# A change to a kernel

A Trainium2 kernel in raw Bass. Each change is traced through the code before it is run; then its result is given, and at the end why.

## The inputs

From the reference program:

~~~python
D_MODEL = 1024
BATCH = 1
SEQ = 256
DEPTH = 2
GRID_W = 64
CTX_LEN = 256
N_MIXERS = 3
N_MOD = 9
D_FF = 2816
MACARON_W = 0.5
NORM_EPS = 1e-6
NEG_INF = -1e9
DA_HEADS = 8
DA_HEAD_DIM = 64
DA_Q_BLOCK = 128
ROPE_BASE = 10000.0
ROPE_PAIRS = DA_HEAD_DIM // 4
NA_HEADS = 16
NA_HEAD_DIM = D_MODEL // NA_HEADS
NA_ROWS = 8
NA_COLS = 16
RW_HEAD = 64
RW_HEADS = D_MODEL // RW_HEAD
RW_DECAY_LORA = 64
RW_AAA_LORA = 64
RW_GATE_LORA = 160
RW_LN_EPS = 64e-5
RMS_EPS = 1e-6
Q_BLOCK = 128
MLA_HEADS = 4
MLA_NOPE = 64
MLA_ROPE = 32
MLA_V = 64
MLA_Q_LORA = 256
MLA_KV_LORA = 128
MLA_WIDTH = MLA_HEADS * MLA_V
ROPE_THETA = 10000.0
GDN_HEADS = 4
GDN_DK = 128
GDN_DV = 128
GDN_CONV = 4
GDN_CHUNK = 64
GDN_WIDTH = GDN_HEADS * GDN_DV
MOBA_HEADS = 4
MOBA_DH = 64
MOBA_BLOCK = 256
MOBA_TOPK = 3
MOBA_WIDTH = MOBA_HEADS * MOBA_DH
T5_BUCKETS = 32
T5_MAX_DIST = 2048
MIX_WIDTH = MLA_WIDTH + GDN_WIDTH + MOBA_WIDTH
IN_COLS = sum(IN_SIZES)
_drawn_inputs = setup_inputs
def setup_inputs(seed=0):
    out = dict(first_inputs(seed))
    for name, value in second_inputs(seed + 1).items():
        if name != "x":
            out[name + "_2"] = value
    return out
def setup_inputs(seed=0):
    import zlib
    import numpy as np
    out = dict(_drawn_inputs(seed))
    spreads = {}
    factors = {'da_subln_g': 3.15,
     'na_rpb': 5.884,
     'norm_w_2': 6.126,
     'mla_q_norm_2': 8.0,
     'mla_kv_norm_2': 8.0,
     'gdn_norm_w_2': 8.0,
     't5_table_2': 3.663,
     'final_norm_w_2': 2.808}
    for name, (base, spread) in spreads.items():
        noise = np.random.default_rng([zlib.crc32(name.encode()), seed]).standard_normal(out[name].shape)
        drawn = base * np.exp(spread * noise) if base else spread * noise
        out[name] = __import__('jax').numpy.asarray(drawn.astype(out[name].dtype))
    for name, factor in factors.items():
        out[name] = (out[name] * factor).astype(out[name].dtype)
    return out
~~~

## The kernel

This version passes the check below. Parts that the changes do not touch are left out, as marked.

~~~python
from contextlib import ExitStack, contextmanager
import numpy as np
import concourse.bass as bass
from concourse import mybir
F32 = mybir.dt.float32
F32R = mybir.dt.float32r
ALU = mybir.AluOpType
ACT = mybir.ActivationFunctionType
AX = mybir.AxisListType
P = 128
D = 1024
DC = D // P
# ... lines 13 to 20 left out
SLOT = DC * 256
# ... lines 22 to 113 left out
    def up(self, k=1):
        self.n += k
        return self.now()
# ... lines 117 to 122 left out
    def take(self):
        bank = self.first + self.n % self.count
        free = self.n // self.count
        if self.turn is not None:
            free = self.turn + free
        return bank, self.up(), free
# ... lines 129 to 131 left out
        before = [t.n for t, _ in tallies]
# ... lines 133 to 144 left out
def build(nc, A, out, const, tab_dram, rows_dram):
    with ExitStack() as ctx:
        def sb(name, shape):
            return ctx.enter_context(nc.sbuf_tensor(name, shape, F32))
        def sem(name):
            return ctx.enter_context(nc.semaphore(name))
        banks = ctx.enter_context(nc.psum_tensor("banks", [P, 8, 512], F32))
        psum = [banks[:, b, :] for b in range(8)]
        hT = sb("hT", [P, DC, T])
        with nc.sbuf_tensor("scratch", [P, 2 * DC * T], F32) as scratch:
            pass
        uR = ctx.enter_context(nc.sbuf_tensor("uR", [P, 2, DC, T], F32R))
        with nc.sbuf_tensor("gR", [P, 2, F0, T], F32R) as gR:
# ... lines 158 to 161 left out
        wh = ctx.enter_context(nc.sbuf_tensor("wh", [P, 2, SLOT], F32R))
        wl = ctx.enter_context(nc.sbuf_tensor("wl", [P, 2, SLOT], F32R))
# ... lines 164 to 172 left out
        half = sb("half", [P, 2, T])
        rootR = ctx.enter_context(nc.sbuf_tensor("rootR", [P, 2, 2 * TT], F32R))
        identR = ctx.enter_context(nc.sbuf_tensor("identR", [P, P], F32R))
        with nc.sbuf_tensor("ada_buf", [P, 768 + DC * ADA_N], F32) as ada_buf:
# ... lines 177 to 182 left out
        negm = sb("negm", [P, 2, 2, 2])
# ... lines 184 to 252 left out
        qsq = half[:, :, :].rearrange("p a (b n) -> p (a b) n", n=SEQ)
# ... lines 254 to 278 left out
        w_hi = sem("w_hi")
        w_lo = sem("w_lo")
# ... lines 281 to 289 left out
        w_half = sem("w_half")
# ... lines 291 to 322 left out
        sc_full = sem("sc_full")
# ... lines 324 to 332 left out
        negm_ready = sem("negm_ready")
# ... lines 334 to 427 left out
        def steps(text):
            words = [word.split("@") for word in text.split()]
            return [((a.split(".")[0], *map(int, a.split(".")[1:])), [int(b) for b in "".join(rest)]) for a, *rest in words]
        HY_PE_BANKS = steps("""
            W.5.1 W.7.1 W.6.0 W.6.1 W.14.0 W.14.1 W.4.0 W.4.1 St.1@2 W.3.0 W.3.1 W.0.0 W.0.1 W.11.0
            Di.1.0@3 Di.1.1@4 St.0@5 Gt@2 W.1.0 KK.0@6 Di.0.0@7 Cb.1@2 Cu@3 Cb.0@4 Ms@5 T.4.0@7 Di.0.1@3 W.9.0
            W.9.1 Md.1@7 Md.0@4 KK.1@5 TL.0@2 Mv.1@6 Mk.0@7 TY.0@3 Mv.0@2 Mk.1@6 Mp@7 QK.0@3 QK.1@2 L.1.0@6 W.8.0
            W.8.1 TL.1@3 P.1.0@65 W.2.0 TY.1@2 Mq.0@4 L.2.0@7 W.2.1 P.2.0@32 L.1.1@5 T.8.0@6 T.8.1@4 Mr.0@7 P.1.1@52
            L.3.0@3 Mq.1@6 L.2.1@4 W.15.0 Mr.1@3 P.3.0@25 P.2.1@64 W.15.1 L.4.0@3 W.13.0 L.3.1@2 P.4.0@54 As.0@6
            As.1@7 As.2@3 P.3.1@24 L.5.0@5 At.0@6 As.3@7 L.4.1@5 At.1@2 P.5.0@46 P.4.1@35 At.2@7 Av.0@2 L.6.0@4
            Av.1@6 Av.2@7 At.3@2 P.6.0@4 L.5.1@3 Av.3@5 W.13.1 P.5.1@76 W.12.0 L.6.1@2 F.1@4 W.12.1 F.2@3 F.3@5
            As.4@6 P.6.1@7 W.10.0 F.4@2 As.5@4 F.5@3 As.6@5 At.4@7 F.6@6 Av.4@2 As.7@3 At.5@4 At.6@7 Fs@5 Av.5@2
            W.10.1 Av.6@6 At.7@4 Fd.0@5 Fd.1@3 O.0.0 Av.7@2 O.0.1 O.0.2 O.0.3 O.1.0 O.1.1 O.2.0 O.2.1 O.3.0
            O.3.1""")
        HY_PE = [tok for tok, _ in HY_PE_BANKS]
        HY_ACT = [tok for tok, _ in steps("""
            Ld.0 We.5 Ld.1 We.7 S.5 Ld.2 We.6 S.7 We.14 Ld.3 S.6 Ld.4 We.4 Ld.5 We.3 S.4 Ld.6 We.0 S.3 We.11 Ld.7 Gt Ge
            We.1 Ld.8 T.4.0 De.1 De.0 Eg We.9 Ld.9 Mv.1 Mk.0 TY.0 Mv.0 Mk.1 L.1.0 We.8 Ld.10 TY.1 Mq.0 L.2.0 S.8
            We.2 Ld.11 L.1.1 T.8.0 T.8.1 L.3.0 Mq.1 L.2.1 We.15 Ld.12 L.4.0 L.3.1 As.0 As.1 L.5.0 At.0 As.2 L.4.1
            As.3 At.1 At.2 L.6.0 At.3 L.5.1 We.13 Ld.13 L.6.1 F.1 We.12 Ld.14 F.2 F.3 As.4 F.5 As.5 At.4 As.6 F.6
            At.5 As.7 At.6 U.0 We.10 U.2 At.7 U.4 U.6 Ld.15 Ld.16 Sq.0 Ld.17 Sq.1 Ld.18 Sq.2 Sq.3
            Ld.19""")]
        HY_DVE = [tok for tok, _ in steps("""
            Re.0 C.5 Re.1 C.7 Re.2 C.6 Re.3 St.1 Re.4 Di.1.1 C.4 Re.5 C.3 Di.1.0 Re.6 Sc.1.0 Sc.1.1 St.0 Ga Re.7
            Di.0.0 Gb Di.0.1 Sc.0.0 Cu Cb.1 Cb.0 Ms Re.8 Md.1 Md.0 KK.0 Me.1 Sc.0.1 TL.0 Xa.0 Re.9 Lm.1.0 Xt.0 QK.0
# ... lines 453 to 459 stand in the diff
            return l * len(same) + same.index(tok) + 1
        def last(l, order, *toks):
            return max(count(l, order, *tok) for tok in toks)
        def hy_products():
            plan, uses, full = {}, [0] * 8, dict.fromkeys("wg", 0)
            def take(key, kind, taken, counted=1):
                full[kind] += counted
                plan[key] = (taken, [uses[b] for b in taken], full[kind])
                for b in taken:
                    uses[b] += 1
            for l in range(LAYERS):
                for tok, taken in HY_PE_BANKS:
                    if tok[0] == "W":
                        b = HY_BLOCKS.index(tok[1])
                        if b == 0:
                            take((l, "W", tok[1]), "w", [0, 1])
                            take((l, "W", HY_BLOCKS[1]), "w", [2])
                        elif tok[2] == 0:
                            take((l, "W", tok[1]), "w", [(b + 1) % 2])
                    elif tok[0] == "O":
                        if tok[1] == 0 and tok[2] == 0:
                            for j in range(2):
                                take((l, "O", 0, j), "w", [j], j)
                        elif tok[1] == 3:
                            take((l, *tok), "w", [(6, 3)[tok[2]]])
                        elif tok[1] and tok[2] == 0:
                            take((l, "O", tok[1]), "w", [1 + tok[1]])
# ... lines 487 to 491 left out
        HY_DIAGS = [tok for tok in HY_DVE if tok[0] in ("Di", "Md", "Fd")]
        HY_STATS = [tok for tok in HY_DVE if tok[0] in ("St", "Ms", "Fs")]
        def hy_diag(tok):
            a = {"Di": lambda g, p: (8 * g + 4 * p, 4), "Md": lambda p: (16 + 2 * p, 2), "Fd": lambda p: (24 + 4 * p, 4)}[tok[0]](*tok[1:])
            return (*a, diags[HY_DIAGS.index(tok) % 2])
# ... lines 497 to 520 left out
        def da_products():
            plan, uses, full, turn = {}, [0] * 8, 0, 0
            def take(key, bank=None, counted=1):
                nonlocal full, turn
                full += counted
                if bank is None:
                    bank = turn % 2
                    turn += 1
                plan[key] = (bank, uses[bank], full)
                uses[bank] += 1
            for n in range(-8, -5):
                take(("unit", n), 6 if n == -6 else n + 10)
            for n in DA_STEPS:
                g, i = da_unit(n)
                if i is not None and n >= -5:
                    take(("unit", n), n + 10 if n < -4 else None)
                if da_rot(n) is not None:
                    take(("rot", n), 6 + n % 2 if n < 0 else None)
                for what, after in (("stats", 3), ("spread", 4)):
                    h = da_head(n, after)
                    if h is not None:
                        take((what, h), after - 1 if h == 6 else after + 1 if h == 7 else None)
                if n in DA_TURNS:
                    take(("turn", n), None, 0)
                if n == DA_PIECE:
                    take(("ada", n), None, 0)
# ... lines 547 to 553 stand in the diff
            for m in range(-8, 24):
                bank = 6 if m == -6 else m + 10 if m < -4 else turn % 2
                turn += m >= -4
                full += 1
                plan["unit", m] = (bank, uses[bank], full)
                uses[bank] += 1
                if m == NA_TURN:
                    bank = turn % 2
                    turn += 1
                    plan["turn", m] = (bank, uses[bank], full)
                    uses[bank] += 1
            return plan, uses
        NG, NG_USES = na_products()
        SC0, TR0 = 32, 32
        def fill_parts(st, j):
            if st == "na":
                return [(ada_buf[:, 1280:4864].rearrange("p (k n) -> p k n", k=7), 0, 7),
                        (probn[:, 0:1, 0:ADA_N], 7, 8)]
            if j == 0:
                return [(adaw[ADA_HEAD - 1], 0, DC)]
            return [(scratch[:, 9 * T:16 * T].rearrange("p (k n) -> p k n", k=7), 0, 7),
                    (bigc[:, 10:11, 0:ADA_N], 7, 8)]
        def chunks_of(parts):
            return [dst[:, k - k0, :] for dst, k0, k1 in parts for k in range(k0, k1)]
        SIZES = []
# ... lines 579 to 589 left out
        def _(sp):
# ... lines 591 to 598 left out
            def block_in(s, pairs):
                b = nblk.now()
                if not isinstance(b, int) or b >= 2:
                    sp.wait_ge(w_lo, b - 1)
# ... lines 603 to 724 left out
        def _(pe):
            gemm, small, opsum = Banks(0, 4), Banks(4, 2), Banks(6, 2)
            tl = {k: Tally() for k in ("u", "g", "w", "sq", "sum", "diag", "qkv", "v", "probn", "probT", "bias", "on",
                                       "vh", "aa", "ada", "adat", "p", "sq2", "half")}
# ... lines 729 to 799 left out
            def head_together(os, u0):
                w = weights(0, DC, 256)
                late = [x[:, 1, 0:DC * 256].rearrange("p (k n) -> p k n", k=DC) for x in (wh, wl)]
# ... lines 803 to 805 left out
                for k in range(DC):
# ... lines 807 to 815 left out
                    if k == 3:
                        head_mul(3)
                        pe.wait_ge(w_half, tl["half"].up())
# ... lines 819 to 840 left out
            def postnorm(st, c0):
# ... lines 842 to 868 left out
                to, n = run[run.index(st) + 1], FILLS.get(st, 0)
# ... lines 870 to 894 left out
            def weights(s, kc, width):
                pe.wait_ge(w_lo, tl["w"].up())
                return [w[:, s, 0:kc * width].rearrange("p (k n) -> p k n", k=kc) for w in (wh, wl)]
            def by_halves():
                pe.wait_ge(w_half, tl["half"].up())
                return [x[:, 0, :].rearrange("p (k n) -> p k n", k=DC) for x in (wh, wl)], (w_lo, tl["w"].up())
            def first_weights():
                w = weights(0, DC, 256)
                pe.wait_ge(w_half, tl["half"].up())
                return [w, [x[:, 1, 0:DC * 256].rearrange("p (k n) -> p k n", k=DC) for x in (wh, wl)]]
# ... lines 905 to 923 left out
            def da_heads():
# ... lines 925 to 940 left out
                for n in DA_STEPS:
# ... lines 942 to 957 left out
                    if 0 <= m < len(items):
# ... lines 959 to 963 left out
                        for j in range(2):
                            ins = mm(banks[:, 2 + m % 2 * 2 + j, 0:nk], it["q"][j], it["k"][j], start=True, stop=True)
                        ins.then_inc(sc_full, 1)
# ... lines 967 to 1025 left out
            def na_heads():
# ... lines 1027 to 1043 left out
                for m in NA_STEPS:
# ... lines 1045 to 1065 left out
                    if j == 0 and 0 <= n - 1 < NA_N:
# ... lines 1067 to 1072 left out
                        pe.wait_ge(probT_ready, probT0 + 2 * n)
                        for kt in range(TT):
                            for h in range(2):
                                ins = mm(psum[7][64 * h:64 * h + 64, it["tile"] * P:it["tile"] * P + P], it["v"][h][kt],
                                         probT[:, h, kt, :], start=(kt == 0), stop=(kt == TT - 1))
                        ins.then_inc(pv_done, 1)
                    if j == 0 and 0 <= n + 2 < NA_N:
                        b, it = n % 2, items[n + 2]
                        pe.wait_ge(qkv_ready, qkv0 + (n + 2) // 4 * 4 + 3 + it["pair"] % 2)
                        pe.wait_ge(sc_free[b], SC0 // 2 + (n + 2) // 2)
                        pe.wait_ge(bias_ready, n + 3)
                        for h in range(2):
                            mm(banks[:, 2 + 2 * b + h, :], it["q"][h], it["k"][h], start=True, stop=False)
                        for h in range(2):
                            ins = mm(banks[:, 2 + 2 * b + h, CTX:T], flip, maskb[:, h, :], start=False, stop=True)
                        ins.then_inc(sc_full, 1)
                    if 0 <= n < NA_N:
                        if j == 0:
                            pe.wait_ge(probn_ready, probn0 + n + 1)
                        pe.wait_ge(tr_free, TR0 + m)
                        for kt in range(TT):
                            ins = nc.tensor.transpose(psum[6][:, kt * P:kt * P + P], prob[:, n % 2, j, kt * P:kt * P + P], ident)
                        ins.then_inc(tr_full, 1)
                    if m == NA_OUT:
                        for b in range(2):
# ... lines 1098 to 1105 stand in the diff
                                               both(u2, k, slice(CTX, T)), k == 0, k == DC - 1)
                            if k == DC - 1:
                                ins.then_inc(gemm_full, 1)
                tl["qkv"].up(16)
                tl["v"].up(16)
                tl["probn"].up(NA_N)
                tl["probT"].up(2 * NA_N)
            def hybrid(l):
                if l:
                    prenorm()
                tl["vh"].up()
                u0 = tl["u"].n
                tl["u"].up(DC + 4)
                items = list(hy_items())
                rows = l * 4
                w = {}
                def take(*key):
                    taken, uses, _ = HP[(l, *key)]
                    for b, n in zip(taken, uses):
                        if n:
                            pe.wait_ge(hb_free[b], n)
                    return psum[taken[0]]
                def four(o, pairs):
                    for h in range(GH):
                        parts = pairs(h)
# ... lines 1131 to 1137 left out
                for tok in HY_PE:
                    kind, *at_ = tok
                    if kind == "W":
                        n, j = at_
                        b = HY_BLOCKS.index(n)
# ... lines 1143 to 1196 left out
                    elif kind in ("Di", "Fd"):
                        _, _, d = hy_diag(tok)
                        pe.wait_ge(hd_ready, l * len(HY_DIAGS) + HY_DIAGS.index(tok) + 1)
# ... lines 1200 to 1277 left out
                    elif kind == "Fs":
# ... lines 1279 to 1285 left out
                    elif kind == "Ms":
                        pe.wait_ge(we_done, last(l, HY_ACT, ("We", 0), ("We", 1)))
                        o = take(*tok)
                        for t in range(2):
                            for k in range(2):
                                mm(o[:, t:t + 1], half[:, 0, k * SEQ + t * P:k * SEQ + t * P + P], ones[:, 0:1],
                                   start=(k == 0), stop=(k == 1))
                        for t in range(2):
                            ins = mm(o[:, 2 + t:3 + t], half[:, 1, t * P:t * P + P], ones[:, 0:1], start=True, stop=True)
                        ins.then_inc(hg_full, 1)
                    elif kind == "Md":
                        _, _, d = hy_diag(tok)
                        pe.wait_ge(hd_ready, l * len(HY_DIAGS) + HY_DIAGS.index(tok) + 1)
# ... lines 1299 to 1339 left out
                    elif kind == "As":
# ... lines 1341 to 1359 left out
                    elif kind == "At":
                        i = at_[0]
                        nt = items[i]["tile"] + 1
                        pe.wait_ge(hprob_ready, count(l, HY_DVE, "At", i))
# ... lines 1364 to 1368 left out
                    elif kind == "Av":
                        i = at_[0]
                        it, t = items[i], items[i]["tile"]
                        if i < 4:
                            pe.wait_ge(mv_ready, last(l, HY_ACT, *[("Mv", kt) for kt in range(t + 1)]))
                        else:
                            pe.wait_ge(we_done, count(l, HY_ACT, "We", 14))
                        pe.wait_ge(hprobT_ready, count(l, HY_ACT, "At", i))
                        o = take(*tok)
                        for kt in range(t + 1):
                            for j in range(2):
                                ins = mm(o[64 * j:64 * j + 64, 0:P], it["v"][j][kt], hprobT[:, i % 2, j, kt, :],
                                         start=(kt == 0), stop=(kt == t))
                        ins.then_inc(hg_full, 1)
                    elif kind == "O":
                        b, j = at_
                        cols = slice(j * P, j * P + P)
                        if b == 0:
                            if j == 0:
                                w["out"] = weights(0, DC, 256)
                                w["two"] = [take("O", 0, c_) for c_ in range(2)]
                            pe.wait_ge(u_ready, u0 + DC + count(0, HY_DVE, "V", 2 * j))
                            for k in (2 * j, 2 * j + 1):
                                for c_ in range(2):
                                    ins = product_step(w["two"][c_][:, 0:SEQ], both(w["out"], k, slice(c_ * P, c_ * P + P)),
                                                       both(u2, k, slice(CTX, T)), k == 0, k == DC - 1)
# ... lines 1395 to 1401 stand in the diff
                        if b == 3:
                            w["o"] = take(*tok)
                        a = j * SEQ if b < 3 else 0
                        ins = product3(w["o"][:, a:a + SEQ],
                                       [(both(w["out"], k, cols), both(u2, k, slice(CTX, T)), None) for k in range(DC)])
                        if j or b == 3:
                            ins.then_inc(hw_full, 1)
            tl["g"].up(2)
            pe.wait_ge(const_in, 16)
            pe.wait_ge(x_in, 32)
            for k in range(DC):
                if k == 4:
                    pe.wait_ge(vec_in, 16 * 12)
                    o = sbank()
                    for j, r in enumerate((128, 89, 72, 96)):
                        ins = nc.tensor.transpose(o[:, j * P:j * P + r], vraw[0:r, j, :], ident[0:r, 0:r])
                    ins.then_inc(small_full, 1)
                b, _, _ = gemm.take()
                if k >= 4:
                    pe.wait_ge(h_ready, k - 3)
                o = psum[b]
                for t in range(TT):
                    ins = nc.tensor.transpose(o[:, t * P:t * P + P], stage[:, t, k * P:k * P + P], ident)
                ins.then_inc(gemm_full, 1)
            own_stats()
# ... lines 1427 to 1514 left out
        def _(act):
            gemm, small = Banks(0, 4), Banks(4, 2)
            own = Tally()
            tl = {k: Tally() for k in ("h", "var", "n", "g", "gm", "sq", "negm", "probn", "pv", "o", "vh", "aa", "head",
                                       "yadd", "w0", "w1", "split", "ada", "p")}
            def do(ins, *signals):
                ins.then_inc(act_step, 1)
                act.wait_ge(act_step, own.up())
                for s in signals:
                    act.sem_inc(s, 1)
# ... lines 1525 to 1573 left out
            def lead(s, n=SLOT):
                act.wait_ge(gemm_full, gemm.now())
                act.wait_ge(w_in[s], tl["w0" if s == 0 else "w1"].up(32))
                tl["split"].up()
                do(A_(wh[:, s, 0:n], wraw[:, s, 0:n], ACT.Copy), w_hi)
            def lead_next():
                b = tl["split"].n
                if b < len(SIZES):
                    lead(b % 2, SIZES[b])
            def lead_tail():
                s = tl["split"].n % 2
                act.wait_ge(w_in[s], tl["w0" if s == 0 else "w1"].up(32))
                do(A_(wh[:, s, TAIL:SLOT], wraw[:, s, TAIL:SLOT], ACT.Copy), n0_tail)
            def lead_front(a, e, ready):
                s = tl["split"].n % 2
                if ready is w_hi:
                    tl["split"].up()
                act.wait_ge(gemm_full, gemm.now())
                do(A_(wh[:, s, a:e], wraw[:, s, a:e], ACT.Copy), ready)
            def lead_halves():
                act.wait_ge(w_in[0], tl["w0"].up(32))
                lead_front(0, SLOT // 2, n0_half)
                lead_front(SLOT // 2, SLOT, w_hi)
            def lead_columns():
                s = tl["split"].n % 2
                assert SIZES[tl["split"].n] == SLOT
                tl["split"].up()
                act.wait_ge(gemm_full, gemm.now())
                act.wait_ge(w_in[s], tl["w0" if s == 0 else "w1"].up(32))
                for j, ready in enumerate((n1_half, w_hi)):
                    hi, raw = [x[:, s, :].rearrange("p (k n) -> p k n", k=DC)[:, :, j * P:j * P + P] for x in (wh, wraw)]
# ... lines 1605 to 1608 left out
            def da_heads():
# ... lines 1610 to 1612 left out
                negm0, probn0, pv0 = tl["negm"].n, tl["probn"].n, tl["pv"].n
                for n in DA_STEPS:
                    g, i = da_unit(n)
                    m = n + 1
                    if 0 <= m < len(items):
                        b, nk = m % 2, items[m]["nk"]
                        act.wait_ge(negm_ready, negm0 + m + 1)
                        if m >= 2:
                            act.wait_ge(probn_ready, probn0 + m - 1)
                        for j, total in enumerate((sums1[:, m:m + 1], rsum[:, b, 0, 1:2])):
                            do(A_(prob[:, b, j, 0:nk], banks[:, 2 + 2 * b + j, 0:nk], ACT.Exp, bias=negm[:, b, 1, j:j + 1],
# ... lines 1624 to 1656 left out
                tl["negm"].up(len(items))
                tl["probn"].up(len(items))
                tl["pv"].up(len(items))
            def na_heads():
                negm0, probn0, pv0 = tl["negm"].n, tl["probn"].n, tl["pv"].n
                for m in NA_STEPS:
                    g, i = da_unit(m)
                    n, j = divmod(m, 2)
                    if j == 0 and 0 <= n + 1 < NA_N:
                        b = (n + 1) % 2
                        act.wait_ge(negm_ready, negm0 + n + 2)
                        if n >= 1:
                            act.wait_ge(tr_full, TR0 + 2 * n)
                        for h in range(2):
                            do(A_(prob[:, b, h, :], banks[:, 2 + 2 * b + h, :], ACT.Exp, bias=negm[:, b, 1, h:h + 1],
# ... lines 1672 to 1687 left out
                    if 0 <= n < NA_N:
# ... lines 1689 to 1696 left out
                    elif m == NA_LEAD[1]:
                        lead_front(SLOT // 2, SLOT, w_hi)
# ... lines 1699 to 1701 left out
                tl["negm"].up(NA_N)
                tl["probn"].up(NA_N)
                tl["pv"].up(NA_N)
            def hybrid(l):
# ... lines 1706 to 1716 left out
                for tok in HY_ACT:
                    kind, *at_ = tok
                    if kind == "Ld":
                        b = at_[0]
                        key = ("W", HY_BLOCKS[b]) if b < 16 else ("O", b - 16, 1) if b in (16, 19) else ("O", b - 16)
# ... lines 1722 to 1726 left out
                    elif kind == "We":
# ... lines 1728 to 1731 left out
                        if n == HY_BLOCKS[0]:
                            o3, frees = banks[:, 0:2, 0:SEQ], [hb_free[0], hb_free[1]]
# ... lines 1734 to 1742 left out
                        elif n == 1:
                            do(A_(ckv, o[:, 0:SEQ], ACT.Copy), free)
                            act.wait_ge(hg_full, HP[l, "St", 0][2])
                            do(A_(half[:, 0, :], cq, ACT.Square))
                            do(A_(half[:, 1, 0:SEQ], ckv, ACT.Square), we_done)
# ... lines 1748 to 1822 left out
                    elif kind == "As":
                        i = at_[0]
                        b, nk = i % 2, items[i]["nk"]
                        act.wait_ge(peak_ready, count(l, HY_DVE, "As", i))
                        if i >= 2:
                            act.wait_ge(hg_full, HP[l, "At", i - 2][2])
                        o, free = product(hg_full, *tok)
                        for j in range(2):
                            do(A_(hprob[:, b, j, 0:nk], o[:, j * SEQ:j * SEQ + nk], ACT.Exp, bias=negm[:, b, 1, j:j + 1],
                                  accum_out=rsum[:, b, 0, j:j + 1]), *([free, hexp_ready] if j else []))
                    elif kind == "At":
# ... lines 1834 to 1850 left out
                    elif kind == "U":
                        k = at_[0]
                        act.wait_ge(hw_full, HP[l, "W", HY_BLOCKS[-1]][2])
                        if k == 0:
                            act.wait_ge(y_taken, last(l, HY_DVE, *[("Y", i) for i in range(4)]))
                        elif k == 6:
                            act.wait_ge(y_taken, last(l, HY_DVE, *[("Y", i) for i in range(4, 8)]))
                        else:
                            act.wait_ge(y_scaled, count(l, HY_DVE, "Fc", k // 2 - 1))
# ... lines 1860 to 1899 left out
            for st in run:
                c0, streams = shape_of(st)
                if st in SUB:
# ... lines 1903 to 1909 left out
                    elif FILLS.get(run[run.index(st) - 1]):
                        ada_out(fill_bank(st))
                if st.startswith("ffn"):
                    w = T - c0
                    one = "p (a n) -> p a n"
                    for part, kc in enumerate((F0, FC - F0)):
# ... lines 1916 to 1918 left out
                        def gate_pair(i, first, last):
                            for s in range(2):
# ... lines 1921 to 1923 left out
                                do(A_(half[:, s, 0:w], o[:, 0:w], ACT.Silu), silu_ready)
# ... lines 1925 to 1930 left out
                                do(A_(gR[:, 0, 2 * i + s:2 * i + s + 1, c0:T], half[:, s:s + 1, 0:w], ACT.Copy), gh_ready)
# ... lines 1932 to 1935 left out
                        with repeat(act, kc // 2 - sum(alone), (gemm, 4), (own, 6 + len(ada)), (tl["g"], 2), (tl["gm"], 2),
                                    (tl["w0"], 32), (tl["w1"], 32), (tl["split"], 2), *ada) as i:
                            ada_load(carries, n0, i)
                            for s in range(2):
# ... lines 1940 to 1942 left out
                                do(A_(half[:, s, 0:w], o[:, 0:w], ACT.Silu), silu_ready)
# ... lines 1944 to 1946 left out
                                do(A_(gR[:, 0, bass.ds(i * 2 + s + 2 * alone[0], 1), c0:T], half[:, s:s + 1, 0:w], ACT.Copy),
# ... lines 1948 to 1962 left out
                    for k in range(DC):
# ... lines 1964 to 1972 left out
                        if c0:
# ... lines 1974 to 1976 left out
                            elif k == DC - 1:
                                lead_front(SLOT // 2, SLOT, w_hi)
                        elif k == DC - 3:
                            lead_tail()
                        elif k == DC - 2:
                            lead_front(0, SLOT // 2, n0_half)
                            lead_front(SLOT // 2, TAIL, w_hi)
# ... lines 1984 to 1986 left out
                    if FILLS.get(st) == 2:
                        ada_out(fill_bank(run[run.index(st) + 1]))
# ... lines 1989 to 2013 left out
        def _(pool):
# ... lines 2015 to 2020 left out
            for st in run:
# ... lines 2022 to 2031 left out
                for tok in HY_STATS if st.startswith("hy") else ():
# ... lines 2033 to 2036 left out
                    elif tok[0] == "Fs":
# ... lines 2038 to 2042 left out
        def _(dve):
            gemm, small = Banks(0, 4), Banks(4, 2)
            own = Tally()
            tl = {k: Tally() for k in ("root", "wide", "silu", "exp", "pv", "aa", "sq", "sq2", "copy", "gy", "split", "uh", "gh", "ada", "half", "sums",
                                       "tail", "cols")}
            V = nc.vector
            def do(ins, *signals):
                ins.then_inc(vec_step, 1)
                dve.wait_ge(vec_step, own.up())
                for s in signals:
                    dve.sem_inc(s, 1)
# ... lines 2054 to 2104 left out
            def low(to, streams, k):
                a = slice(CTX * streams[0], T)
                if k == 1 and FILLS.get(run[run.index(to) - 1]) == 2:
# ... lines 2108 to 2111 left out
            def head_norm(to):
                rs, free = product(small)
                b = tl["split"].n + 1
# ... lines 2115 to 2133 left out
                dve.wait_ge(w_hi, tl["split"].up())
                rest_columns(b, 0, w_half)
                rest_columns(b, 1, w_lo)
# ... lines 2137 to 2151 left out
            def rest(s, n=SLOT):
                dve.wait_ge(w_hi, tl["split"].up())
                do(V.tensor_tensor(wl[:, s, 0:n], wraw[:, s, 0:n], wh[:, s, 0:n].bitcast(F32), ALU.subtract), w_lo)
            def rest_next():
                b = tl["split"].n
                if b < len(SIZES):
                    rest(b % 2, SIZES[b])
            def rest_columns(b, j, *signals, ks=slice(0, DC)):
                def half_of(x):
                    return x[:, b % 2, :].rearrange("p (k n) -> p k n", k=DC)[:, ks, j * P:j * P + P]
                do(V.tensor_tensor(half_of(wl), half_of(wraw), half_of(wh).bitcast(F32), ALU.subtract), *signals)
            def rest_halves():
                b = tl["split"].n
                dve.wait_ge(n0_half, tl["half"].up())
                rest_flat(b, 0, SLOT // 2, w_half)
                dve.wait_ge(w_hi, tl["split"].up())
                rest_flat(b, SLOT // 2, SLOT, w_lo)
            def rest_flat(b, a, e, *signals):
                s = b % 2
                do(V.tensor_tensor(wl[:, s, a:e], wraw[:, s, a:e], wh[:, s, a:e].bitcast(F32), ALU.subtract), *signals)
            def residual(st, c0, streams, chunk, to):
# ... lines 2173 to 2182 left out
                for k in range(DC - 1):
# ... lines 2184 to 2188 left out
                    elif k == DC - 3:
                        b = tl["split"].n
                        dve.wait_ge(w_hi, tl["split"].up())
# ... lines 2192 to 2197 left out
                    if feed and c0 and k == DC - 2:
                        b = tl["split"].n
                    elif feed and k == DC - 3:
                        b = tl["split"].n
# ... lines 2202 to 2206 left out
                elif feed:
                    dve.wait_ge(n0_half, tl["half"].up())
                    rest_flat(b, 0, SLOT // 2)
                else:
                    rest_flat(b, SLOT // 2, SLOT, w_lo)
# ... lines 2212 to 2214 left out
                if feed and c0:
                    dve.wait_ge(n0_half, tl["half"].up())
                    rest_flat(b, 0, SLOT // 4)
                elif feed:
                    dve.wait_ge(w_hi, tl["split"].up())
                    rest_flat(b, SLOT // 2, TAIL, w_lo)
# ... lines 2221 to 2231 left out
                else:
                    dve.wait_ge(n1_half, tl["cols"].up())
                    rest_columns(b + 1, 0, ks=slice(0, DC // 2))
# ... lines 2235 to 2242 left out
                if feed and c0:
                    dve.wait_ge(w_hi, tl["split"].up())
                    rest_flat(b, SLOT // 2, SLOT, w_lo)
                else:
                    rest_columns(b + 1, 0, w_half, ks=slice(DC // 2, DC))
# ... lines 2248 to 2264 left out
                if feed and c0:
                    dve.wait_ge(n1_half, tl["cols"].up())
                    rest_columns(b, 0, w_half)
# ... lines 2268 to 2282 left out
                dve.wait_ge(w_hi, tl["split"].up())
                rest_columns(b, 1, w_lo)
# ... lines 2285 to 2289 left out
            def da_heads():
                items = list(da_items())
                exp0, pv0 = tl["exp"].n, tl["pv"].n
                for n in DA_STEPS:
                    g, i = da_unit(n)
                    m = n + 1
                    if 0 <= m < len(items):
                        b, nk = m % 2, items[m]["nk"]
                        dve.wait_ge(sc_full, m + 1)
                        do(V.reduce_max(negm[:, b, 1, :], banks[:, 2 + 2 * b:4 + 2 * b, 0:nk], AX.X, negate=True), negm_ready)
# ... lines 2300 to 2323 left out
                    if i is not None:
# ... lines 2325 to 2329 left out
                        if j is not None:
# ... lines 2331 to 2333 left out
                            do(V.tensor_tensor(half[:, 0, 0:SEQ], psum[slot][:, 0:SEQ], c("sin"), ALU.mult), ga_free[slot])
                            do(V.tensor_tensor(x, x, c("cos"), ALU.mult))
                            do(V.tensor_tensor(x, x, half[:, 0, 0:SEQ], ALU.add), rope_ready)
# ... lines 2337 to 2346 left out
                        if n == max(25 + h, 4 * h + 9):
                            split_heads(h, 0)
                    if n in DA_TURNS:
                        slot = GA["turn", n][0]
                        ada_add(psum[slot], ga_free[slot])
                tl["exp"].up(len(items))
                tl["pv"].up(len(items))
                tl["sq"].up(8)
                obank[0] += 8
            def na_heads():
                items = list(na_items())
                exp0, pv0 = tl["exp"].n, tl["pv"].n
                def tables(n):
                    p, t = items[n]["pair"], items[n]["tile"]
                    if n:
                        dve.wait_ge(sc_full, SC0 + n)
                    if p == 0:
                        dve.wait_ge(rawb_in[0] if t else rawb_first, 16 * 2)
                    elif t == 0 and 2 * p == HH:
                        dve.wait_ge(rawb_in[1], 16 * 4)
                    raw = rawb[t][2 * p // HH][:, 2 * p % HH, 0:1]
                    raw = bass.AP(tensor=raw.tensor, offset=raw.offset,
                                  ap=[raw.ap[0], [T if t and 2 * p >= HH else SPAN, 2], [RPB_C, ROWS], [1, GRID_W]])
                    def over(name):
                        a = c(name)
                        return bass.AP(tensor=a.tensor, offset=a.offset, ap=[a.ap[0], [0, 2], [0, ROWS], [1, GRID_W]])
# ... lines 2373 to 2385 stand in the diff
                        do(V.reciprocal(rsum[:, b, 1, :], rsum[:, b, 0, :]))
                        for h in range(2):
                            x = prob[:, b, h, :]
                            do(V.tensor_scalar(x, x, rsum[:, b, 1, h:h + 1], None, ALU.mult), *([probn_ready] if h else []))
                    if m - 1 > -7 and split_unit(*da_unit(m - 1)):
                        rest_next()
                    p, r = divmod(m - 5, 4)
                    if r == 0 and 0 <= p < 8:
                        dve.wait_ge(pv_done, pv0 + 2 * p + 2)
# ... lines 2395 to 2400 stand in the diff
                    if i is not None:
                        if i >= 4:
                            slot, _, full = NG["unit", m]
                            dve.wait_ge(ga_full, full)
                            do(V.tensor_copy(vtok[:, i - 4, g * 256:g * 256 + 256], psum[slot][:, 0:256]), ga_free[slot], v_ready)
                        if m == -7:
                            rest_halves()
                    for p in range(8):
                        if m == max(25 + p, 4 * p + 7):
                            split_heads(p, CTX)
                    if m == NA_REST[0]:
                        dve.wait_ge(n0_half, tl["half"].up())
                        rest_flat(tl["split"].n, 0, SLOT // 2)
                    elif m == NA_REST[1]:
                        b = tl["split"].n
                        dve.wait_ge(w_hi, tl["split"].up())
                        rest_flat(b, SLOT // 2, SLOT, w_lo)
                tl["exp"].up(NA_N)
                tl["pv"].up(NA_N)
                obank[0] += 8
            def hybrid(l):
                if l:
                    pair_variance()
                    own_parts(CTX)
                    b = tl["split"].n
                    dve.wait_ge(w_hi, tl["split"].up())
                    rest_columns(b, 0, w_half)
                    first_norm("hy1", CTX, [1])
                    rest_columns(b, 1, w_lo)
# ... lines 2430 to 2452 left out
                for tok in HY_DVE:
                    kind, *at_ = tok
                    if kind == "Re":
# ... lines 2456 to 2477 left out
                    elif kind in ("Di", "Fd", "Md"):
                        a, nt, d = hy_diag(tok)
                        of = {"Di": ("St", *at_[0:1]), "Fd": ("Fs",), "Md": ("Ms",)}[kind]
                        n = HY_DIAGS.index(tok)
                        if n >= 2:
                            dve.wait_ge(hg_full, HP[(l, *HY_DIAGS[n - 2])][2])
                        dve.wait_ge(root_ready, root0 + HY_STATS.index(of) + 1)
# ... lines 2485 to 2571 left out
                    elif kind == "Fs":
                        o, free = product(hg_full, *tok)
                        statistics(o, free, [(24, 32, 0, 1.0 / P, EPS)])
                    elif kind == "Fz":
# ... lines 2576 to 2579 left out
                    elif kind == "Fc":
                        p = at_[0]
                        o, free = product(hg_full, "Fd", p)
# ... lines 2583 to 2600 left out
                    elif kind == "Mr":
# ... lines 2602 to 2604 left out
                        tmp = two(half[0:MLA_QK, 0, :])
                        do(V.tensor_tensor(tmp, two(o[0:MLA_QK, :]), rep(c("sin96")[0:MLA_QK, :], 2), ALU.mult), free)
                        do(V.tensor_tensor(x, x, rep(c("cos96")[0:MLA_QK, :], 2), ALU.mult))
                        do(V.tensor_tensor(x, x, tmp, ALU.add), mr_ready)
                    elif kind == "Mp":
                        o, free = product(hg_full, *tok)
                        do(V.tensor_tensor(half[64:96, 0, 0:SEQ], o[64:96, 0:SEQ], c("sin96")[64:96, :], ALU.mult), free)
                        do(V.tensor_tensor(half[64:96, 1, 0:SEQ], mk[64:96, 0, :], c("cos96")[64:96, :], ALU.mult))
                        do(V.tensor_tensor(mk[64:96, :, :], rep(half[64:96, 0, 0:SEQ], 4), rep(half[64:96, 1, 0:SEQ], 4),
                                           ALU.add), mp_ready)
                    elif kind == "As":
                        i = at_[0]
                        b, nk = i % 2, items[i]["nk"]
                        o, _ = product(hg_full, *tok)
                        do(V.reduce_max(negm[:, b, 1, :], two(o)[:, :, 0:nk], AX.X, negate=True), peak_ready)
                    elif kind == "At":
                        i = at_[0]
                        b, nk = i % 2, items[i]["nk"]
                        dve.wait_ge(hexp_ready, count(l, HY_ACT, "As", i))
                        do(V.reciprocal(rsum[:, b, 1, :], rsum[:, b, 0, :]))
                        for j in range(2):
                            x = hprob[:, b, j, 0:nk]
                            do(V.tensor_scalar(x, x, rsum[:, b, 1, j:j + 1], None, ALU.mult), *([hprob_ready] if j else []))
                    elif kind == "Y":
                        i = at_[0]
                        k, t = i // 2, items[i]["tile"]
                        o, free = product(hg_full, "Av", i)
# ... lines 2632 to 2637 stand in the diff
                        V.tensor_tensor(uR[:, 1, k:k + 2, CTX:T], yc[:, k:k + 2, :],
                                        uR[:, 0, k:k + 2, CTX:T].bitcast(F32), ALU.subtract).then_inc(u_ready, 1)
                    elif kind == "Ss":
                        b = at_[0]
                        dve.wait_ge(sq_ready, tl["sq"].up(4 if b == 1 else 2))
                        do(V.tensor_tensor(two(normsum), two(normsum), yT[:, 2 * b:2 * b + 2, CTX:T], ALU.add))
                        if b == 2:
                            tl["sq"].up(2)
                            dve.sem_inc(sum_ready, 1)
                    elif kind == "Oe":
                        b = at_[0]
                        x = hT[:, 2 * b:2 * b + 2, CTX:T]
                        def weighted(k):
                            if l == LAYERS - 1:
                                do(V.tensor_scalar(bigc[:, k, CTX:T], hT[:, k, CTX:T], vec[:, 1, V_FIN + k:V_FIN + k + 1], None,
                                                   ALU.mult))
                        if b == 3:
                            for j in range(2):
                                k = 2 * b + j
                                o, free = product(hw_full, "O", b, j)
                                do(V.tensor_tensor(hT[:, k, CTX:T], hT[:, k, CTX:T], o[:, 0:SEQ], ALU.add), free, h_ready)
                                weighted(k)
                        elif b == 0:
                            dve.wait_ge(hw_full, HP[l, "O", 0, 1][2])
                            do(V.tensor_tensor(x, x, banks[:, 0:2, 0:SEQ], ALU.add), hb_free[0], hb_free[1], h_ready, h_ready)
                        else:
                            o, free = product(hw_full, "O", b)
# ... lines 2665 to 2692 left out
            for j in range(2):
                do(V.tensor_tensor_reduce(half[:, 0, 0:64], lamv[:, 128 * j:128 * j + 64],
# ... lines 2695 to 2698 left out
            for st in run:
                c0, streams = shape_of(st)
                to = run[run.index(st) + 1] if st != run[-1] else None
                if st == run[0]:
                    head_norm(st)
                if st.startswith("ffn"):
# ... lines 2705 to 2707 left out
                    for part, kc in enumerate((F0, FC - F0)):
                        ada = [(tl["ada"], 1)] if st in ADA_STAGES else []
                        alone = [c0 > 0 and part == 0, c0 > 0]
                        def gate_pair(i, first, last):
                            for s in range(2):
# ... lines 2713 to 2715 left out
                                do(V.tensor_tensor(half[:, s, 0:w], half[:, s, 0:w], o[:, 0:w], ALU.mult),
# ... lines 2717 to 2723 left out
                                do(V.tensor_tensor(gR[:, 1, k:k + 1, c0:T], half[:, s:s + 1, 0:w],
# ... lines 2725 to 2729 left out
                        with repeat(dve, kc // 2 - sum(alone), (gemm, 4), (own, 6 + len(ada)), (tl["silu"], 2), (tl["gh"], 2),
                                    (tl["split"], 2), *ada) as i:
                            for s in range(2):
# ... lines 2733 to 2737 left out
                                do(V.tensor_tensor(half[:, s, 0:w], half[:, s, 0:w], o[:, 0:w], ALU.mult),
# ... lines 2739 to 2742 left out
                                do(V.tensor_tensor(gR[:, 1, k, c0:T], half[:, s:s + 1, 0:w],
# ... lines 2744 to 2820 left out
~~~

## The check

Each version is built for the chip and then run in the instruction-level simulator with its race detector on. The run must end, and the outputs must be finite and agree with the reference within bounds. A version can fail by a data race, a semaphore race, a deadlock, NaN or inf, wrong values, a read of memory that it has not written, or a refusal by the build. The simulator fills memory that was never written with NaN and refuses most reads of bytes that still belong to an earlier tile. The race detector takes semaphore waits and drains, with what follows from them, as order. Queue order serves between TensorE's matmuls and transposes, except in the row-tile case below; on another engine it does not order a compute instruction's write after an earlier compute instruction's read, whatever the distance. It also counts as data races, when nothing orders them, two engines on one PSUM bank and 32-partition quadrant, reads included; two matmuls from different row tiles of one tiling mode into one bank and quadrant; and two Pool instructions in which different Q7 cores both read or both write the same 16 partitions, the cores being counted from each operand's start partition. A wait on an engine's compute instruction covers its earlier compute instructions. Most reads of SBUF or PSUM bytes last written under another tensor's name are refused, padding included.

## Change 1, to the kernel above

~~~diff
--- before.py
+++ after.py
@@ -453,7 +453,7 @@
             Lm.2.0 KK.1 QK.1 Me.0 Mp TL.1 Xa.1 P.1.0 C.8 Lm.1.1 Lm.3.0 Xt.1 P.2.0 Lm.2.1 Re.10 P.1.1 Lm.4.0 Re.11
             Lm.3.1 Dv Mr.1 P.3.0 P.2.1 Mr.0 Lm.5.0 Re.12 Lm.4.1 P.4.0 As.0 As.1 Dq At.0 P.3.1 At.1 As.2 As.3 Lm.5.1
             Lm.6.0 At.2 P.5.0 At.3 Y.0 P.4.1 Y.2 Y.1 P.6.0 Lm.6.1 Y.3 P.5.1 Re.13 Re.14 P.6.1 As.4 F.4 At.4 As.5
-            As.6 At.5 Y.4 At.6 Fz As.7 Fs Y.5 At.7 Fd.0 Fd.1 Y.6 V.0 Fc.0 Fc.1 V.2 Y.7 V.4 V.6 Re.15 Oe.0 Re.16 Oe.1
+            As.6 At.5 Y.4 At.6 Fz As.7 Fs Y.5 At.7 Fd.0 Fd.1 Y.6 V.0 Fc.0 Fc.1 V.2 Y.7 V.4 V.6 Rc Oe.0 Re.16 Oe.1
             Re.17 Ss.1 Oe.2 Re.18 Ss.2 Oe.3""")]
         def count(l, order, *tok):
             same = [x for x in order if x[0] == tok[0]]
@@ -547,7 +547,9 @@
             return plan, uses
         GA, GA_USES = da_products()
         NA_STEPS = range(-8, 36)
-        NA_OUT = 28
+        NA_OUT = 26
+        NA_KS = [26, 27, 28, 29, 30, 31, 33, 35]
+        NA_EARLY = 24
         NA_N = 16
         def na_products():
             plan, uses, full, turn = {}, list(GA_USES), GA["spread", 7][2], 0
@@ -1098,8 +1100,8 @@
                             pe.wait_ge(ga_free[b], NG_USES[b])
                         w = weights(0, DC, 256)
                         os = [gbank() for c_ in range(2)]
-                    k = m - NA_OUT
-                    if 0 <= k < DC:
+                    if m in NA_KS:
+                        k = NA_KS.index(m)
                         pe.wait_ge(on_ready, tl["on"].up())
                         for c_ in range(2):
                             ins = product_step(os[c_][:, 0:SEQ], both(w, k, slice(c_ * P, c_ * P + P)),
@@ -1395,7 +1397,12 @@
                             if j == 3:
                                 ins.then_inc(hw_full, 1)
                             continue
-                        if j == 0:
+                        if b == 1:
+                            pe.wait_ge(*((w_lo, tl["w"].up()) if j else (w_half, tl["half"].up())))
+                            w["out"] = [x[:, 1, :].rearrange("p (k n) -> p k n", k=DC) for x in (wh, wl)]
+                            if j == 0:
+                                w["o"] = take("O", 1)
+                        elif j == 0:
                             w["out"] = weights(b % 2, DC, 256)
                             if b < 3:
                                 w["o"] = take("O", b)
@@ -2373,13 +2380,15 @@
                     x = maskb[:, :, :].rearrange("p h (r n) -> p h r n", r=ROWS)
                     do(V.tensor_tensor(x, raw, over("win"), ALU.mult))
                     do(V.tensor_tensor(x, x, over("notwin"), ALU.add), bias_ready)
+                def peak(n):
+                    b = n % 2
+                    dve.wait_ge(sc_full, SC0 + n + 1)
+                    do(V.reduce_max(negm[:, b, 1, :], banks[:, 2 + 2 * b:4 + 2 * b, :], AX.X, negate=True), negm_ready)
                 for m in NA_STEPS:
                     g, i = da_unit(m)
                     n, j = divmod(m, 2)
-                    if j == 0 and 0 <= n + 1 < NA_N:
-                        b = (n + 1) % 2
-                        dve.wait_ge(sc_full, SC0 + n + 2)
-                        do(V.reduce_max(negm[:, b, 1, :], banks[:, 2 + 2 * b:4 + 2 * b, :], AX.X, negate=True), negm_ready)
+                    if m <= NA_EARLY and j == 0 and 0 <= n + 1 < NA_N:
+                        peak(n + 1)
                     if j == 0 and 0 <= n < NA_N:
                         b = n % 2
                         dve.wait_ge(exp_ready, exp0 + n + 1)
@@ -2395,6 +2404,8 @@
                         do(V.tensor_copy(bigc[:, p, CTX:T], psum[7][:, 0:SEQ]), o_taken, head_ready)
                     if j == 1 and 0 <= n + 3 < NA_N:
                         tables(n + 3)
+                    if m > NA_EARLY and j == 1 and 0 <= n + 2 < NA_N:
+                        peak(n + 2)
                     if m == NA_TURN:
                         slot = NG["turn", m][0]
                         ada_add(psum[slot], ga_free[slot])
@@ -2632,6 +2643,11 @@
                         dve.wait_ge(we_done, count(l, HY_ACT, "We", 2 if k < 2 else 15))
                         gate = (mgate if k < 2 else cgate)[:, k % 2, t * P:t * P + P]
                         do(V.tensor_tensor(yc[:, (0, 1, 6, 7)[k], t * P:t * P + P], o[:, 0:P], gate, ALU.mult), free, y_taken)
+                    elif kind == "Rc":
+                        b = tl["split"].n
+                        dve.wait_ge(w_hi, tl["split"].up())
+                        rest_columns(b, 0, w_half)
+                        rest_columns(b, 1, w_lo)
                     elif kind == "V":
                         k = at_[0]
                         dve.wait_ge(uh_ready, tl["uh"].up())
~~~

### Trace

1. The hunks in order.
 - `HY_DVE`: token `Re.15` becomes `Rc`, at the same place between `V.6` and `Oe.0`.
 - `NA_OUT` goes from 28 to 26. `NA_KS = [26..31, 33, 35]` and `NA_EARLY = 24` are new.
 - PE `na_heads`: the output product's chunk k runs at the listed steps. It touches banks 0 and 1, `on_ready`, `ga_free` and `w_lo`.
 - PE `O`: b == 1 waits `w_half` for j = 0 and `w_lo` for j = 1, and takes slot 1 of `wh`/`wl`.
 - DVE `na_heads`: `peak(n)` is factored out. Up to m = 24 it stays on even steps, and after that it runs as `peak(n + 2)` on odd steps. It touches banks 2..5, `negm`, `sc_full` and `negm_ready`.
 - The odd-step call is placed after `tables(n + 3)`.
 - DVE `hybrid`: the `Rc` branch calls `rest_columns` twice, on `w_half` and then `w_lo`.

2. Which block does `Rc` split? The 20 `Ld` tokens map b < 16 to W blocks and 16..19 to O blocks. `Ld.b` follows the end of block b and leads the block two later in the same slot. `Re.0`, after `Ld.0`, therefore makes block 2, and `Re.15` made block 17, which is O.1. A layer has 20 blocks, an even number, so block 17 sits in slot 1 if the layer base is even. The replaced `weights(b % 2, DC, 256)` names the same slot 1, and `Rc` uses `b % 2` of `tl["split"].n`. The body of `Re` is left out, so any extra duty of `Re.15` cannot be read.

3. Token form: `steps` turns "Rc" into `("Rc",)`, so `kind, *at_` gives an empty `at_`, and the branch reads none of it. `count` filters by kind. Whether an unseen line counts `Re` tokens is not shown.

4. Counts of `Rc`. `dve.wait_ge(w_hi, tl["split"].up())` advances once, as `rest` does. `w_lo` rises once, after the second half, and `w_half` rises once more. PE takes `tl["half"].up()` at O.1.0 and `tl["w"].up()` at O.1.1. The conditional expression evaluates only one tally per visit. Per layer that is one extra `w_half` on each side, outside any `repeat`. The next `w_half` in the printed code is in the next stage's opening, after `Oe.3`, and PE meets it in the same order. All increments come from DVE through `do`, which waits `vec_step` before `sem_inc`, so they are ordered among themselves.

5. Data of O.1. Does PE read columns not yet written? For j = 0, `cols` is 0:128, and `rest_columns(b, 0, w_half)` wrote those for all eight k. The `wh` columns follow from ACT through `w_hi`, DVE and `w_half`. DVE may write `wl` columns 128:256 while PE reads 0:128, but these bytes are disjoint. For j = 1, `w_lo` follows the second write.

6. Reuse of slot 1. `take("O", 1)` still plans one count, and `if j or b == 3` increments `hw_full` only at j = 1, after the `w_lo` wait. `Ld.17` needs that count before overwriting `wh`, so both DVE reads of `wh` and all PE reads are covered. The load into `wraw` waits on `w_lo`, which now comes after both halves have been read. PE O.1.0 waits on `Rc`. `Rc` waits on `w_hi` from `Ld.15`, tied to block 15, whose product is earlier on PE. No cycle forms.

7. Neighbours of `Rc`: `V.6` leaves a write to `uR[:, 1, ...]` in flight with no `vec_step` wait. `Rc` touches `wl`, `wraw` and `wh` only, so the missing wait is harmless.

8. `peak` coverage. Even steps: m = -2 gives `peak(0)`, m = 10 gives `peak(6)`, m = 24 (n = 12) gives `peak(13)`. Odd steps: m = 25 gives `peak(14)`, m = 27 (n = 13) gives `peak(15)`, and m = 29 gives 16, which is out of range. Each of 0..15 appears once and in order, so `negm_ready` counts are unchanged.

9. Can `peak(14)` at m = 25 overwrite `negm[:, 0, 1, :]` while ACT still reads it for item 12? DVE at m = 24 waited `exp_ready` for exp0 + 13, which is item 12's exponentials. For `peak(15)` at m = 27, m = 26 waited exp0 + 14, which covers item 13. The bank reads follow `sc_full`, SC0 + 15 and SC0 + 16, and ACT reads those banks only after `negm_ready`. Both hazards close.

10. Does ACT's exp(14), started earlier, overwrite `prob` or `rsum` of item 12? It waits `tr_full` ≥ TR0 + 26, which is two transposes for each of items 0..12. The last of those follows `probn_ready` for item 12, after DVE's reads of `rsum`. Exp(15) waits TR0 + 28 in the same way.

11. Does the earlier `sc_full` wait block? `peak(14)` needs scores 14, issued by PE at m = 24. `tables(15)` just before it already waits SC0 + 15. `peak(15)` needs scores 15, at PE m = 26 and before the output product in that step. These need `bias_ready` 16, from `tables(15)` at DVE m = 25, which precedes `peak(14)`. They also need `sc_free[1]` after exp(13), at ACT step 24. Closed.

12. `on_ready` against the new steps. `split_heads(p, CTX)` runs at max(25 + p, 4p + 7): 25, 26, 27, 28, 29, 30, 31, 35. PE consumes at 26, 27, 28, 29, 30, 31, 33, 35.
 - m = 26, k = 0: needs DVE 25, which needs PE 24's `pv_done` and `sc_full`.
 - m = 28, k = 2: needs DVE 27, hence scores 15 at PE 26.
 - m = 29, k = 3: needs DVE 28, which waits exp(14). That needs `negm_ready` from DVE 25 and transposes through PE 25.
 - m = 30, k = 4: needs DVE 29, which waits `pv_done` for 14 items, the last at PE 28.
 - m = 31, k = 5: needs DVE 30, which waits exp(15), hence DVE 27 and transposes through PE 27.
 - m = 33, k = 6: needs DVE 31.
 - m = 35, k = 7: needs DVE 35. DVE 33 wants 16 `pv_done`, the last at PE 32.
 No printed wait points forward. The inner waits of `split_heads` are left out.

13. Banks 0 and 1 at m = 26. `na_products` places units and the turn at m ≤ 23, and PE waits `ga_free[b]` ≥ `NG_USES[b]` before `gbank()`. Later DVE and ACT work uses banks 2..7. `os` is made at 26, and the first `NA_KS` entry is 26 with k = 0. k = 7 at m = 35 lies inside `NA_STEPS` and still increments `gemm_full`.

14. Weights at m = 26: `weights(0, DC, 256)` waits `w_lo`, raised by DVE's `rest_next` at m = 20. The last input products on `uR` are at m = 23, since `na_products` places units at m ≤ 23.

15. Weighing. No fault follows from the printed lines. The riskiest new access is PE's read of half of slot 1 at O.1.0, closed by `rest_columns(b, 0, w_half)` after the `w_hi` wait. The next risk is the earlier `NA_OUT`, closed for `on_ready` by the step table in 12 and open only through the unseen `split_heads`. A pass is forecast, with a hang as the leading alternative.

Verdict before the run: it passes the check (chance of passing: 84 in 100).

### Result

The version passed the check. It also gave the right result on a Trainium2 chip.

## Why change 1 passed

A near version deadlocked:

~~~text
DeadlockException: Deadlock detected!
simulate(): machine quiescent with 41 timeline(s) still parked — deadlock:
  core 0 I-14263: parked on SemWait { wait: SyncWait { sync_type: semaphore, id: 183, ant_name: Some("negm_ready"), wait_mode: sem_ge_imm, wait_value: Some(48), wait_reg: None }, receive_overhead_ns: 4 }
  core 0 I-16157: parked on SemWait { wait: SyncWait { sync_type: semaphore, id: 159, ant_name: Some("var_ready"), wait_mode: sem_ge_imm, wait_value: Some(18), wait_reg: None }, receive_overhead_ns: 35 }
[cut]
~~~

From that version to this one:

~~~diff
--- before.py
+++ after.py
@@ -2388,5 +2388,5 @@
                     g, i = da_unit(m)
                     n, j = divmod(m, 2)
-                    if m < NA_EARLY and j == 0 and 0 <= n + 1 < NA_N:
+                    if m <= NA_EARLY and j == 0 and 0 <= n + 1 < NA_N:
                         peak(n + 1)
                     if j == 0 and 0 <= n < NA_N:
~~~

The easiest break is the handover of `peak` from even to odd steps. ACT's exponentials need sixteen `negm_ready` increments. In this version `if m <= NA_EARLY and j == 0` issues `peak(0)` to `peak(13)` at m = -2 to 24. `if m > NA_EARLY and j == 1` issues `peak(14)` at 25 and `peak(15)` at 27.

The near version had `m < NA_EARLY`. Its last even peak was `peak(12)` at m = 22, and m = 25 already asked for 14. `peak(13)` was never issued, so only 15 increments came. ACT's wait for item 15 is `negm0 + n + 2` with n = 14. With a base of 32, which matches `SC0`, that is the message's 48, while the count stops at 47. The `var_ready` wait of 18 is likely a later engine held up behind it; the message does not name the pair.

The rule comes from the code: a counted wait needs one increment per item, so the two ranges must meet without a gap. The early peaks are also safe against reuse. DVE has waited `exp0 + n + 1` for items 12 and 13 before it overwrites their `negm` slots.

The trace in hindsight. The forecast was right. Step 8 decided it: it counted every peak from 0 to 15 once, exactly the count that the near version breaks. Steps 9 to 11 rightly closed slot reuse and the earlier `sc_full` waits. The doubts that rested on left-out lines, namely the body of `Re` in step 2, unseen users of the `Re` count in step 3 and the inside of `split_heads` in step 12, are settled by the passing run as far as completion and values go. The slot parity assumed in step 2 is settled as well.

To carry over. When a signalled action moves from one loop step to another past a threshold, list the item issued at the last old step and the first new step, and compare the total of increments with the last counted wait.
